# A change to a kernel

A Trainium2 kernel in Tile. Each change is traced through the code before it is run; then its result is given, and at the end why.

## The inputs

From the reference program:

~~~python
D_MODEL = 1024
BATCH = 1
SEQ = 1024
DEPTH = 2
CTX_LEN = 256
GRID_W = 64
NA_HEADS = 4
NA_HEAD_DIM = 64
NA_WIN_ROWS = 8
NA_WIN_COLS = 16
NA_QBLOCK_COLS = 16
NA_KBLOCK_COLS = 32
MLA_HEADS = 4
MLA_NOPE_DIM = 64
MLA_ROPE_DIM = 32
MLA_V_DIM = 64
MLA_Q_RANK = 256
MLA_KV_RANK = 128
MLA_QBLOCK = 128
CM_GROUPS = 4
CM_GROUP_DIM = 64
CM_CHUNK = 128
SC_WIDTH = 256
SC_TAPS = 3
NA_WIDTH = NA_HEADS * NA_HEAD_DIM
MLA_WIDTH = MLA_HEADS * MLA_V_DIM
CM_WIDTH = CM_GROUPS * CM_GROUP_DIM
D_MIX = NA_WIDTH + MLA_WIDTH + CM_WIDTH + SC_WIDTH
IN_SIZES = (NA_WIDTH, NA_WIDTH, NA_WIDTH, NA_WIDTH,
            MLA_Q_RANK, MLA_KV_RANK, MLA_ROPE_DIM, MLA_WIDTH,
            CM_WIDTH, CM_WIDTH, CM_WIDTH,
            SC_WIDTH, SC_WIDTH, SC_WIDTH, SC_WIDTH)
D_IN = sum(IN_SIZES)
IN_SPLIT_POINTS = tuple(int(s) for s in np.cumsum(IN_SIZES)[:-1])
ROPE_BASE = 10000.0
NORM_EPS = 1e-6
NEG_INF = -1e9
kernel_name = "hybrid_headgroup_diffusion_block"
def setup_inputs(seed: int = 0) -> dict:
    key = jax.random.key(seed)
    ks = jax.random.split(key, 24)
    f32 = jnp.float32
    def nrm(k, shape, scale):
        return jax.random.normal(k, shape, f32) * scale
    return {
        "x": nrm(ks[0], (BATCH, SEQ, D_MODEL), 1.0),
        "c": nrm(ks[1], (BATCH, D_MODEL), 1.0),
        "ctx": nrm(ks[2], (BATCH, CTX_LEN, D_MODEL), 1.0),
        "c_ctx": nrm(ks[3], (D_MODEL,), 1.0),
        "norm_g": 1.0 + nrm(ks[4], (DEPTH, D_MODEL), 0.02),
        "w_mod": nrm(ks[5], (DEPTH, D_MODEL, 3 * D_MODEL), 0.5 * D_MODEL ** -0.5),
        "b_mod": nrm(ks[6], (DEPTH, 3 * D_MODEL), 0.01),
        "w_in": nrm(ks[7], (DEPTH, D_MODEL, D_IN), D_MODEL ** -0.5),
        "na_rpb": nrm(ks[8], (DEPTH, NA_HEADS, 2 * NA_WIN_ROWS - 1, 2 * NA_WIN_COLS - 1), 0.1),
        "mla_qn_g": 1.0 + nrm(ks[9], (DEPTH, MLA_Q_RANK), 0.02),
        "mla_w_uq": nrm(ks[10], (DEPTH, MLA_Q_RANK, MLA_HEADS * (MLA_NOPE_DIM + MLA_ROPE_DIM)), MLA_Q_RANK ** -0.5),
        "mla_kvn_g": 1.0 + nrm(ks[11], (DEPTH, MLA_KV_RANK), 0.02),
        "mla_w_ukv": nrm(ks[12], (DEPTH, MLA_KV_RANK, MLA_HEADS * (MLA_NOPE_DIM + MLA_V_DIM)), MLA_KV_RANK ** -0.5),
        "cm_ln_g": 1.0 + nrm(ks[13], (DEPTH, CM_WIDTH), 0.02),
        "cm_w_s": nrm(ks[14], (DEPTH, CM_GROUPS, CM_CHUNK, CM_CHUNK), CM_CHUNK ** -0.5),
        "cm_b_s": 1.0 + nrm(ks[15], (DEPTH, CM_GROUPS, CM_CHUNK), 0.02),
        "sc_w": nrm(ks[16], (DEPTH, SC_TAPS, SC_WIDTH), SC_TAPS ** -0.5),
        "w_out": nrm(ks[17], (DEPTH, D_MIX, D_MODEL), D_MIX ** -0.5),
        "final_g": 1.0 + nrm(ks[18], (D_MODEL,), 0.02),
    }
def setup_inputs(seed=0):
    import zlib
    import numpy as np
    out = dict(_drawn_inputs(seed))
    spreads = {}
    factors = {'ctx': 4.721,
     'norm_g': 6.786,
     'b_mod': 5.656,
     'na_rpb': 64.0,
     'mla_qn_g': 45.49,
     'mla_w_uq': 4.696,
     'mla_kvn_g': 49.529,
     'cm_ln_g': 64.0,
     'cm_b_s': 64.0,
     'final_g': 8.28}
    for name, (base, spread) in spreads.items():
        noise = np.random.default_rng([zlib.crc32(name.encode()), seed]).standard_normal(out[name].shape)
        drawn = base * np.exp(spread * noise) if base else spread * noise
        out[name] = jnp.asarray(drawn.astype(out[name].dtype))
    for name, factor in factors.items():
        out[name] = (out[name] * factor).astype(out[name].dtype)
    return out
~~~

## The kernel

This version passes the check below. Parts that the changes do not touch are left out, as marked.

~~~python
from contextlib import ExitStack
import numpy as np
import concourse.bass as bass
import concourse.tile as tile
from concourse import mybir
from concourse.masks import make_identity
from concourse._compat import with_exitstack
F32 = mybir.dt.float32
F32R = mybir.dt.float32r
AF = mybir.ActivationFunctionType
ALU = mybir.AluOpType
AX = mybir.AxisListType
PSUM = bass.MemoryType.PSUM
DRAM = bass.MemoryType.DRAM
D = 1024
SEQ = 1024
CTX = 256
TOK = SEQ + CTX
DEPTH = 2
# ... lines 20 to 27 left out
KC = D // 128
CHUNKS = ((0, 512), (512, 512), (1024, 256))
# ... lines 30 to 36 left out
BLOCKS = ("cu0", "cu1", "cg0", "cg1", "dc0", "dh0", "db0", "dg0", "dc1", "dh1", "db1", "dg1",
          "ckv0", "cq0", "cq1", "ak0", "ak1", "aq0", "aq1", "bg0", "bg1", "ag0", "ag1")
KCS = (0, 8, 24, 32)
CLS = (0, 1, 1, 2)
V_NG, V_BM, V_QN, V_KV, V_LN, V_SC, V_FG = 0, 8, 32, 34, 35, 37, 43
NV = 51
def _rope_tables():
    nf = 8
    t = np.arange(SEQ)
# ... lines 46 to 51 left out
    c = np.stack([cos, cos], axis=2).reshape(SEQ, 32)
    s = np.stack([-sin, sin], axis=2).reshape(SEQ, 32)
# ... lines 54 to 56 left out
def _bias_index():
    out = np.empty((2, 3, 128, 384), np.int64)
    for half in range(2):
        for cls, cb in enumerate((0, 1, 3)):
            q = np.arange(128)
            r = 8 * half + q // 16
            qc = cb * 16 + q % 16
            i = np.arange(384) // 32
            j = np.arange(384) % 32
            kr = 4 * half + i
            kc = KCS[cb] + j
            rs = np.clip(r - 4, 0, 8)
            cs = np.clip(qc - 8, 0, 48)
            ok = ((kr[None] >= rs[:, None]) & (kr[None] < rs[:, None] + 8)
                  & (kc[None] >= cs[:, None]) & (kc[None] < cs[:, None] + 16))
            ri = kr[None] - r[:, None] + 7
            ci = np.clip(kc[None] - qc[:, None], -15, 15) + 15
            out[half, cls] = np.where(ok, ri * 31 + ci, 15 * 31)
    return out
@with_exitstack
def backbone(ctx: ExitStack, tc: tile.TileContext, a, yT, dbg=None):
    nc = tc.nc
    act, dve, pool, sp = nc.scalar, nc.vector, nc.gpsimd, nc.sync
    dbg = dbg or {}
    const = ctx.enter_context(tc.tile_pool(name="const", bufs=1))
    sb = ctx.enter_context(tc.tile_pool(name="sb", bufs=1))
# ... lines 83 to 96 stand in the diff
        elif len(shape) == 3:
            v = v.rearrange("p (a b c) -> p a b c", a=shape[0], b=shape[1])
        return v
    def PS(tag, shape):
        uid[0] += 1
        n = int(np.prod(shape))
        t = ps.tile([128, 512], F32, tag=tag, name=f"ps{tag}{uid[0]}", bufs={"b": 5, "t": 2, "v": 1}[tag])
        v = t[:, :n]
        if len(shape) == 2:
            v = v.rearrange("p (a b) -> p a b", a=shape[0])
        elif len(shape) == 3:
            v = v.rearrange("p (a b c) -> p a b c", a=shape[0], b=shape[1])
        return v
    def C(name, shape, dt=F32, bufs=1):
        uid[0] += 1
        return const.tile([128] + list(shape), dt, tag=name, name=f"{name}_{uid[0]}", bufs=bufs)
    def after(inst, prev):
        if prev is not None:
# ... lines 115 to 118 left out
    class Pe:
        chained, last = False, None
        def _next(self, m):
            if self.chained:
                after(m, self.last)
                self.last = m
            return m
        def matmul(self, *p, **k):
            return self._next(nc.tensor.matmul(*p, **k))
        def transpose(self, *p, **k):
            return self._next(nc.tensor.transpose(*p, **k))
        def chain(self, on):
            self.chained, self.last = on, None
    pe = Pe()
    def f(ap):
        return ap.bitcast(F32)
    def mm3(out, ops, prev=None):
        n = 3 * len(ops)
        i = 0
        last = None
        for lh, ll, rh, rl in ops:
            for l_, r_ in ((lh, rh), (lh, rl), (ll, rh)):
                m = pe.matmul(out, l_, r_, start=(i == 0), stop=(i == n - 1))
                if i == 0:
                    after(m, prev)
                last = m
                i += 1
        return last
    ident = C("ident", [128])
# ... lines 148 to 187 left out
    def sumsq_add(acc, kc, xa, tag="tmp"):
# ... lines 189 to 191 left out
        else:
            sq = T(tag, [512])
            act.activation(sq[:, :n], xa, AF.Square)
            dve.tensor_tensor(acc[:, :n], acc[:, :n], sq[:, :n], ALU.add)
    def stats_finish(acc, n, more=None):
        nt = n // 128
# ... lines 198 to 226 left out
    def mod_group(l, gi):
# ... lines 228 to 235 left out
        pc = PS("t", [2, 2])
# ... lines 237 to 246 left out
    def mod_group_dve(l, gi):
# ... lines 248 to 256 left out
        pc = T("s", [2, 2, 1])
        dve.tensor_tensor(pc[:, :, :nc_], part[:, :, :nc_, 0:1], part[:, :, :nc_, 1:2], ALU.add)
        mod_store(l, gi, pc[:, :, :, 0], nc_)
    def mod_store(l, gi, pc, nc_=2):
# ... lines 261 to 269 left out
    def split(hi, lo, raw, hi_eng="act", lo_eng="pool"):
        if hi_eng == "act":
            act.copy(hi, raw)
        elif hi_eng == "pool":
            pool.tensor_scalar(hi, raw, 1.0, None, ALU.mult)
        else:
            dve.tensor_copy(hi, raw)
        (pool if lo_eng == "pool" else dve).tensor_tensor(lo, raw, f(hi), ALU.subtract)
    def w_load(src):
        raw = T("wr", [1024])
        sp.dma_start(raw, src)
        return raw
    def w_block(src, scale=None, raw=None, **k):
        if raw is None:
            raw = w_load(src)
        hi, lo = T("wh", [1024], F32R), T("wl", [1024], F32R)
        if scale is None:
            split(hi, lo, raw, **k)
        else:
            act.activation(hi, raw, AF.Copy, scale=scale)
            dve.scalar_tensor_tensor(lo, raw, scale, f(hi), ALU.mult, ALU.subtract)
        return hi.rearrange("p (k n) -> p k n", k=8), lo.rearrange("p (k n) -> p k n", k=8)
    def w_tok(src, ncol, tags=("wh", "wl")):
        out = []
        for hf in range(2):
            th, tl = tags if hf else ("st", "st")
            hi, lo = T(th, [4, ncol], F32R), T(tl, [4, ncol], F32R)
            for q in range(2):
                raw = T("wr", [2, ncol])
                sp.dma_start(raw, src[hf][:, q * 2 * ncol:(q + 1) * 2 * ncol].rearrange("p (k n) -> p k n", k=2))
                split(hi[:, 2 * q:2 * q + 2, :], lo[:, 2 * q:2 * q + 2, :], raw)
            out.append((hi, lo))
        return lambda kc, hl: out[kc // 4][hl][:, kc % 4, :]
# ... lines 303 to 306 left out
        for kc in range(KC):
            h_one(m, c, kc, cond, n, bc, H)
    def h_one(m, c, kc, cond, n, bc, H):
        if c < 2:
            H[c, kc] = T("g", [2, 512], F32R)
            hi, lo = H[c, kc][:, 0, :], H[c, kc][:, 1, :]
        else:
# ... lines 314 to 316 left out
            hi, lo = t[:, kc % 2, 0, :], t[:, kc % 2, 1, :]
        xa = xap(kc, c)
        tmp = T("tmp", [512])[:, :n]
        dve.scalar_tensor_tensor(tmp, xa, m["A"][:, kc, cond:cond + 1], bc, ALU.mult, ALU.mult)
        act.activation(hi, tmp, AF.Identity, bias=m["B"][:, kc, cond:cond + 1])
# ... lines 322 to 324 left out
    def layer(l, H):
        last = l == DEPTH - 1
        v = vecs[l]
        def hap(c, kc, hl):
            if c < 2:
                return H[c, kc][:, hl, :]
            return H[c, kc - kc % 2][:, kc % 2, hl, :]
# ... lines 332 to 338 left out
        scr = {k: dr.tile(s, F32, name=f"scr_{k}{l}", tag=f"scr_{k}{l}") for k, s in
# ... lines 340 to 342 left out
        def map_(fc, c):
            if c < 2:
                if (fc, c) not in M:
                    M[fc, c] = T("x", [512])
                return M[fc, c]
            if (fc // 2, 2) not in M:
                M[fc // 2, 2] = T("x", [2, 256])
            return M[fc // 2, 2][:, fc % 2, :]
        all_chunks = (0, 1, 2) if not last else (0, 1)
        def proj(name, chunks, evac, scale=None):
            b_ = BLOCKS.index(name)
            hi, lo = w_block(a["wtb"][l, b_], scale, first_raw.get((l, b_)))
            for c in chunks:
                p = PS("b", [CHUNKS[c][1]])
                mm3(p, [(hi[:, kc, :], lo[:, kc, :], hap(c, kc, 0), hap(c, kc, 1)) for kc in range(KC)])
                evac(c, p)
            if fillers:
                fillers.pop(0)()
        def gate(c, p, fc):
            n = CHUNKS[c][1]
            sg = T("tmp", [512])[:, :n]
            act.activation(sg, p, AF.Silu)
            m = map_(fc, c)
            pool.tensor_tensor(m, m, sg, ALU.mult)
# ... lines 367 to 370 left out
        def cu(c):
            for j, (hi, lo) in enumerate(cuw):
                p = PS("b", [CHUNKS[c][1]])
                mm3(p, [(hi[:, kc, :], lo[:, kc, :], hap(c, kc, 0), hap(c, kc, 1)) for kc in range(KC)])
                act.activation(map_(4 + j, c), p, AF.Gelu)
        vns = {}
        def cv_tokens(c):
            nt = CHUNKS[c][1] // 128
            vns[c] = T("g", [nt, 4, 64])
            for i in range(nt):
                t = c * 4 + i
                p = PS("b", [256])
                mm3(p, [(htok(t, kc, 0), htok(t, kc, 1), wcv(kc, 0), wcv(kc, 1)) for kc in range(KC)])
                gv = T("v1", [4, 64])
# ... lines 385 to 392 left out
                dve.tensor_scalar(ve, mv[:, :, 1], EPS, None, ALU.add)
                r = rstd_of(ve, 4)
                for g in range(4):
                    dve.tensor_scalar(vns[c][:, i, g, :], gv[:, g, :], mv[:, g, 0:1], r[:, g:g + 1],
                                      ALU.subtract, ALU.mult)
        def cv_gate(c):
            nt = CHUNKS[c][1] // 128
            for j in range(2):
                sgp = PS("b", [nt, 128])
                for i in range(nt):
                    for g in (2 * j, 2 * j + 1):
                        pe.matmul(sgp[(g % 2) * 64:(g % 2) * 64 + 64, i, :], vns[c][:, i, g, :], wsT[:, g, :],
                                  start=True, stop=True)
                t2 = T("tmp", [nt, 128])
                dve.scalar_tensor_tensor(t2, sgp, v[:, V_LN + j:V_LN + j + 1],
                                         bs[:, j, :].unsqueeze(1).to_broadcast([128, nt, 128]), ALU.mult, ALU.add)
                m = map_(4 + j, c).rearrange("p (t n) -> p t n", n=128)
                pool.tensor_tensor(m, m, t2, ALU.mult)
        if l == 0:
            for c in all_chunks:
                cu(c)
            for _ in range(2):
                fillers.pop(0)()
        wcv = early.get(l) or w_tok(a["wcv"][l], 256)
        for c in all_chunks:
            if l > 0:
                cu(c)
# ... lines 420 to 470 stand in the diff
            sq = T("tmp", [512])[:, :n]
            act.activation(sq, p, AF.Square)
            raw = T("tmp", [512])[:, :n]
            act.activation(raw, p, AF.Copy, scale=v[:, V_KV:V_KV + 1])
            pss = PS("t", [nt, 2])
            for i in range(nt):
                pe.matmul(pss[:, i, :], sq[:, i * 128:(i + 1) * 128], ones, start=True, stop=True)
            ve = T("s", [nt])
            dve.tensor_scalar(ve, pss[:, :, 0], 1.0 / 128, EPS, ALU.mult, ALU.add)
            pb = bcast_rows(rstd_of(ve, nt), nt)
            dve.tensor_tensor(raw, raw, pb, ALU.mult)
            st = T("st", [2, 512], F32R)[:, :, :n]
# ... lines 483 to 505 stand in the diff
            for c in all_chunks:
                nt = CHUNKS[c][1] // 128
                pss = PS("t", [nt, 2])
                for i in range(nt):
                    pe.matmul(pss[:, i, :], cqsq[c][:, i * 128:(i + 1) * 128], ones, start=True, stop=True)
                dve.tensor_scalar(ve[:, c * 4:c * 4 + nt], pss[:, :, 0], 1.0 / 256, EPS, ALU.mult, ALU.add)
            r = rstd_of(ve, nq)
            sm = float(np.float32(96) ** np.float32(-0.5))
            dve.tensor_scalar(rq[:, 0, :nq], r, sm, None, ALU.mult)
            dve.tensor_scalar(rq[:, 1, :nq], r, -sm, None, ALU.mult)
        def k_evac(c, p, j):
            o, n = CHUNKS[c]
            st = T("st", [2, 512], F32R)[:, :, :n]
# ... lines 519 to 526 stand in the diff
                s0 = st[:, 0, :].rearrange("p (b r n) -> p b r n", b=4, r=8)
                s1 = st[:, 1, :].rearrange("p (b r n) -> p b r n", b=4, r=8)
            else:
                pv_, s0, s1 = p, st[:, 0, :], st[:, 1, :]
# ... lines 531 to 572 stand in the diff
            sp.dma_start(raw, a["wuq"][l])
            hi, lo = T("wr", [2, 512], F32R), T("wr", [2, 512], F32R)
            for k in range(2):
                s_ = v[:, V_QN + k:V_QN + k + 1]
                act.activation(hi[:, k, :], raw[:, k * 512:(k + 1) * 512], AF.Copy, scale=s_)
                dve.scalar_tensor_tensor(lo[:, k, :], raw[:, k * 512:(k + 1) * 512], s_, f(hi[:, k, :]),
                                         ALU.mult, ALU.subtract)
            up["q"] = hi, lo
            raw = T("st", [512])
            sp.dma_start(raw, a["wukv"][l])
            t = T("g", [2, 512], F32R)
            split(t[:, 0, :], t[:, 1, :], raw)
            up["k"] = t[:, 0, :], t[:, 1, :]
            for c in (2, 0, 1):
                o, n = CHUNKS[c]
                ck[c] = T("g", [2, n], F32R)
                pool.dma_start(ck[c], scr["ck"][:, :, o:o + n].rearrange("h p n -> p h n"))
            for c in (0, 1) if last else (2, 0, 1):
                o, n = CHUNKS[c]
                if c == 2:
                    t = T("g", [2, 2, n], F32R)
                for j in range(2):
                    cq[c, j] = t[:, j] if c == 2 else T("g", [2, n], F32R)
                    pool.dma_start(cq[c, j], scr["cq"][:, j * 128:(j + 1) * 128, o:o + n].rearrange("h p n -> p h n"))
        ev = [0]
        def evac(dst, src):
            ev[0] += 1
            if ev[0] % 2 == 0:
                dve.tensor_copy(dst, src)
            else:
                act.copy(dst, src)
        def row_sums(rs, nq_):
            ssum = T("s", [nq_, 2, 1])
            dve.tensor_reduce(ssum, rs, AX.X, ALU.add)
            rc = T("s", [nq_, 2, 1])
            dve.reciprocal(rc, ssum)
            rb = T("tmp", [nq_, 2, 64])
            dve.tensor_copy(rb, rc.to_broadcast([128, nq_, 2, 64]))
            return rb
        def normalise(rb, nq_, m_view, pv, shape3=None):
            pb = PS("t", [nq_ * 128])
            for q in range(nq_):
                pe.transpose(pb[:, q * 128:(q + 1) * 128], rb[:, q].rearrange("p h n -> p (h n)"), ident)
            g = T("tmp", [nq_ * 128])
            gv = g if shape3 is None else g.rearrange(shape3[0], **shape3[1])
            pbv = pb if shape3 is None else pb.rearrange(shape3[0], **shape3[1])
# ... lines 619 to 622 left out
        def mla_keys(pair):
# ... lines 624 to 626 left out
            for c in (2, 0, 1):
                o, n = CHUNKS[c]
                p = PS("b", [n])
                s_ = slice(pair * 128, pair * 128 + 128)
# ... lines 631 to 639 left out
        def mla_values():
            ukh, ukl = up["k"]
            for c in range(3):
                nt = CHUNKS[c][1] // 128
                vt = T("g", [nt, 256])
                for i in range(0, nt, 2):
                    p = PS("b", [2, 256])
                    prev = None
                    for k in range(2):
                        s_ = slice((i + k) * 128, (i + k + 1) * 128)
# ... lines 650 to 652 left out
        class Mla:
            def __init__(self, pair, q0, cidx, keys):
                self.pair, self.q0, self.cidx, self.keys = pair, q0, cidx, keys
                self.o = q0 - CHUNKS[cidx][0]
                self.ks = [8, 9] + (list(range(8)) if len(keys) > 1 else [])
                self.P, self.pts = {}, {}
            def prep(self):
# ... lines 660 to 665 left out
                for h in range(2):
                    s_ = slice((2 * pair + h) * 128, (2 * pair + h + 1) * 128)
# ... lines 668 to 678 left out
            def scores(self, h, t):
# ... lines 680 to 682 left out
                st = {}
                def product(i):
                    c = keys[i]
                    K, Q = Ks[self.pair], self.Q
                    if i == 0:
                        st["mx"], st["sps"] = T("s", [len(keys)]), []
                    s_ = PS("b", [CHUNKS[c][1]])
                    mm3(s_, [(Q[:, 0, h, qs], Q[:, 1, h, qs], K[h, c][:, 0, :], K[h, c][:, 1, :])])
                    dve.reduce_max(st["mx"][:, i:i + 1], s_, AX.X)
                    st["sps"].append(s_)
                    if i + 1 == len(keys):
                        softmax()
                def softmax():
# ... lines 696 to 703 left out
                    pc = T("pc", [256])
# ... lines 705 to 712 left out
            def transpose(self, n):
                kk = self.ks[n]
                pt_ = PS("t", [2, 256])
                for h in range(2):
                    for t in range(2):
                        pe.transpose(pt_[:, h, t * 128:(t + 1) * 128], self.P[h, t, kk], ident)
                self.pts[n] = T("pt", [2, 256])
                evac(self.pts[n], pt_)
            def values(self, n):
# ... lines 722 to 724 left out
                for h in range(2):
                    hh = 2 * self.pair + h
# ... lines 727 to 756 left out
        class Na:
            groups = {}
            def __init__(self, half, pair, cb):
                self.half, self.pair, self.cb = half, pair, cb
                self.PT = {}
            def group(self):
                k = (self.half, self.pair)
                if k not in self.groups:
                    qd = []
                    for h in range(2):
                        hh = 2 * self.pair + h
# ... lines 768 to 775 left out
            def prep(self):
                if self.cb == 2:
                    self.bt = na_units[na_units.index(self) - 1].bt
                    return
                self.bt = T("st", [2, 384])
                sp.dma_start(self.bt, a["nab"][l, 2 * self.pair:2 * self.pair + 2, self.half, CLS[self.cb]]
                             .rearrange("h p n -> p h n"))
            def scores(self):
                half, pair, cb = self.half, self.pair, self.cb
                qs = slice(cb * 128, cb * 128 + 128)
                st = {}
# ... lines 787 to 800 left out
                def context():
                    g = self.group()
                    qd, rs, mx, pl, pc = g["qd"], g["rs"], st["mx"], self.pl, self.pc
                    s_ = PS("b", [2, 256])
# ... lines 805 to 820 left out
            def transpose(self, n):
                js = self.jobs[n]
                pt_ = PS("t", [len(js), 128])
                for k, (i, h) in enumerate(js):
                    src = (self.pl[:, h, i * 128:i * 128 + 128] if i < 3
                           else self.pc[h][:, (i - 3) * 128:(i - 2) * 128])
                    pe.transpose(pt_[:, k, :], src, ident)
                self.PT[n] = T("pt", [len(js), 128])
                evac(self.PT[n], pt_)
            def values(self, n):
# ... lines 831 to 834 left out
                for k, (i, h) in enumerate(self.jobs[n]):
                    hh = 2 * self.pair + h
# ... lines 837 to 860 left out
        class Both:
            def __init__(self, small, large):
                self.small, self.large = small, large
            def prep(self):
                self.small.prep()
                self.large.prep()
# ... lines 867 to 877 left out
        class NaCtx:
            def __init__(self, pair):
                self.pair = pair
                self.P = {}
            def prep(self):
                self.qd = T("st", [2, 2, 256], F32R)
                for hl in range(2):
                    for dup in range(2):
                        pool.dma_start(self.qd[dup * 64:dup * 64 + 64, hl],
                                       scr["q"][hl, self.pair * 128:self.pair * 128 + 128, 1024:1280]
                                       .rearrange("(h p) n -> p h n", p=64))
                self.rs = T("s", [2, 2, 1])
            def scores(self, t):
                s_ = PS("b", [2, 256])
# ... lines 892 to 901 left out
                pc = [T("pc", [256]) for _ in range(2)]
# ... lines 903 to 908 left out
            def steps(self):
                pts = {}
                def transpose(kk):
                    pt_ = PS("t", [2, 256])
                    for h in range(2):
                        for t in range(2):
                            pe.transpose(pt_[:, h, t * 128:(t + 1) * 128], self.P[t][h][:, kk * 128:(kk + 1) * 128],
                                         ident)
                    pts[kk] = T("pt", [2, 256])
                    evac(pts[kk], pt_)
                def first():
                    transpose(0)
                    transpose(1)
                def second():
                    pv = PS("v", [256])
                    for kk in range(2):
                        for h in range(2):
                            hh = 2 * self.pair + h
# ... lines 927 to 948 left out
        def out_block(fb, chunks, w=None, **k):
            hi, lo = w or w_block(a["wout"][l, fb], **k)
            rows = slice(fb * 128, fb * 128 + 128)
            for key in chunks:
# ... lines 953 to 971 left out
                if not last and c < 2:
                    sp.dma_start(x1[rows, o:o + n], xa)
                if key == (1, 256, 256) and fb == 7:
                    more[key] = T("tmp", [512])
# ... lines 976 to 978 left out
                if last:
                    act.activation(xa, xa, AF.Copy, scale=v[:, V_FG + fb:V_FG + fb + 1])
        def finish(key):
            c, s0, n = key
            bc = stats_finish(accs[key], n, more.get(key))
            if not last:
                make_h(l + 1, c, bc, Hn)
                return
            o = CHUNKS[c][0] + s0
            if n == 256:
                for i in range(4):
                    xa = xs[i, key]
                    (pool if i == 0 else dve).tensor_tensor(xa, xa, bc.unsqueeze(1).to_broadcast([128, 2, n]), ALU.mult)
                    (sp, act)[i % 2].dma_start(yT[i * 256:i * 256 + 256, o:o + n].rearrange("(k p) n -> p k n", p=128), xa)
                return
            for fb in range(8):
                xa = x[fb, c]
                (pool if fb % 3 == 2 else dve).tensor_tensor(xa, xa, bc, ALU.mult)
                sp.dma_start(yT[fb * 128:fb * 128 + 128, o:o + n], xa)
        na_units = [Na(half, pair, cb) for half in range(2) for pair in range(2) for cb in range(4)]
        units = []
        for pair in range(2):
            for qb in range(4):
                un = Mla(pair, qb * 256, qb // 2, (0, 1, 2))
                units.append(Both(Mla(pair, 1024, 2, (2,)), un) if qb == 0 and not last else un)
        n0 = len(units)
        units += na_units if last else [Both(NaCtx(i), un) if i < 2 else un for i, un in enumerate(na_units)]
        k0 = (0, 0, 512)
        fetch = {"kc": na_ctx_keys, "vc": na_ctx_values}
        for i in range(4):
            fetch[f"k{i}"] = lambda i=i: na_keys(i)
            fetch[f"v{i}"] = lambda i=i: na_values(i)
            fetch[f"q{i}"] = na_units[4 * i].group
        before = {}
        for at, names in LOADS:
            before.setdefault(n0 + at, []).extend(fetch[n] for n in names.split())
        behind = {na_units[5]: [lambda: merged(0, FCS[:4])], na_units[6]: [lambda: merged(0, FCS[4:6])],
                  na_units[7]: [lambda: merged(0, FCS[6:7])], na_units[8]: [lambda: merged(0, FCS[7:])]}
        for fb in range(8):
# ... lines 1018 to 1030 stand in the diff
            if u + 1 < len(units):
                ps_.insert(len(ps_) // 2 if u + 1 < n0 else 0, units[u + 1].prep)
            queue += ps_
            ends.append(len(queue))
        ahead = [min(e + LEAD + 1, ends[-1]) if u + 1 < n0 else ends[min(u + 1, len(units) - 1)]
                 for u, e in enumerate(ends)] + [ends[-1]]
        at = 0
        def scores_to(n):
            nonlocal at
            while at < n:
# ... lines 1041 to 1043 left out
        mla_values()
        mla_keys(1)
        pe.chain(True)
        for u, un in enumerate(units):
            for fn in before.get(u, []):
                fn()
            scores_to(ahead[u])
            steps = un.steps()
            for k, step in enumerate(steps):
# ... lines 1053 to 1058 stand in the diff
            ks2 = [(1, 0, 512), (2, 0, 256)]
            for fb in range(8):
                out_block(fb, ks2, lo_eng="dve")
                if fb == 0:
                    finish(k0)
                if fb == EARLY:
                    early[l + 1] = w_tok(a["wcv"][l + 1], 256, ("g", "g"))
            for k in ks2:
                finish(k)
        else:
            ws = {fb: (T("g", [1024], F32R), T("g", [1024], F32R)) for fb in range(8)}
            raws = [T(("wr", "wh", "wl")[fb % 3], [1024]) for fb in range(8)]
            for fb in range(8):
                sp.dma_start(raws[fb], a["wout"][l, fb])
            for i in range(2):
                k = (1, 256 * i, 256)
                for fb in range(8):
                    if i == 0:
                        split(*ws[fb], raws[fb], lo_eng="dve" if fb % 2 == 0 else "pool")
                    out_block(fb, [k], [t.rearrange("p (k n) -> p k n", k=8) for t in ws[fb]])
                    if fb == 0:
                        finish(k0 if i == 0 else (1, 0, 256))
            finish((1, 256, 256))
        return Hn
    layer_vecs(0)
    bcs = []
    def x_stats(c):
        n = CHUNKS[c][1]
        acc = T("pt", [512])
        for kc in range(KC):
            sumsq_add(acc, kc, xap(kc, c), "pt")
# ... lines 1090 to 1095 stand in the diff
            load_x(i)
        elif kind == "m":
            mod_load(0, i)
        elif kind == "w":
            raws[0, i] = w_load(a["wtb"][0, i])
        elif kind == "s":
            x_stats(i)
        elif kind == "g":
            mod_group(0, i)
# ... lines 1105 to 1110 stand in the diff
    tabc = C("tabc", [1])
    sp.dma_start(tabc, a["tabc"])
    cond_rows()
    x1 = dr.tile([D, SEQ], F32, name="x1", tag="x1")
    layer_vecs(1)
    todo_mod = [(0, gi) for gi in range(8, 12)] + [(1, gi) for gi in range(12)]
    def mod_filler(i):
        if i > 0:
            mod_group_dve(*todo_mod[i - 1])
# ... lines 1120 to 1122 left out
    for l in range(DEPTH):
        H = layer(l, H)
def _layout(i):
# ... lines 1126 to 1133 left out
    for l in range(DEPTH):
# ... lines 1135 to 1139 left out
        for j in range(2):
            vec[l, :, V_SC + 3 * j:V_SC + 3 * j + 3] = i["sc_w"][l][:, j * 128:(j + 1) * 128].T
# ... lines 1142 to 1198 left out
~~~

## The check

Each version is built for the chip and then run in the instruction-level simulator with its race detector on. The run must end, and the outputs must be finite and agree with the reference within bounds. A version can fail by a data race, a semaphore race, a deadlock, NaN or inf, wrong values, a read of memory that it has not written, or a refusal by the build. The simulator fills memory that was never written with NaN and refuses most reads of bytes that still belong to an earlier tile. Tile gives a tile its slot at its first write; tiles of one tag take their slots in the order in which the code first writes them, while other ready work may be reordered; a deadlock over slots is found when the kernel is built.

## Change 1, to the kernel above

~~~diff
--- before.py
+++ after.py
@@ -83,14 +83,24 @@
     ps = ctx.enter_context(tc.tile_pool(name="ps", bufs=1, space=PSUM))
     dr = ctx.enter_context(tc.tile_pool(name="dr", bufs=1, space=DRAM))
     uid = [0]
-    BUFS = {"x": 20, "g": 24, "wr": 2, "wh": 2, "wl": 2, "st": 2, "tmp": 6, "pt": 6, "v1": 3, "pc": 8, "s": 12}
+    home = {}
+    class Phase:
+        def __init__(self, name, tags):
+            self.cm, self.tags = tc.tile_pool(name=name, bufs=1, reuse_waits="tile"), tags
+            p = self.cm.__enter__()
+            home.update({t: p for t in tags})
+        def close(self):
+            for t in self.tags:
+                del home[t]
+            self.cm.__exit__(None, None, None)
+    BUFS = {"x": 20, "g": 24, "wr": 2, "wh": 2, "wl": 2, "st": 2, "tmp": 6, "pt": 6, "v1": 3, "pc": 8, "s": 12, "o": 4}
     SIZE = {"x": 512, "g": 1024, "wr": 1024, "wh": 1152, "wl": 1152, "st": 1152, "tmp": 512, "pt": 512,
-            "v1": 256, "pc": 256, "s": 40}
+            "v1": 256, "pc": 256, "s": 40, "o": 1024}
     def T(tag, shape, dt=F32):
         uid[0] += 1
         n = int(np.prod(shape))
         assert n <= SIZE[tag], (tag, shape)
-        t = sb.tile([128, SIZE[tag]], dt, tag=tag, name=f"{tag}{uid[0]}", bufs=BUFS[tag])
+        t = home.get(tag, sb).tile([128, SIZE[tag]], dt, tag=tag, name=f"{tag}{uid[0]}", bufs=BUFS[tag])
         v = t[:, :n]
         if len(shape) == 2:
             v = v.rearrange("p (a b) -> p a b", a=shape[0])
@@ -420,51 +430,22 @@
             cv_tokens(c)
             if c > 0:
                 cv_gate(c - 1)
-        cv_tail = [lambda: cv_gate(all_chunks[-1])]
-        for j in range(2):
-            proj(f"cg{j}", all_chunks, lambda c, p: gate(c, p, 4 + j))
-            while cv_tail:
-                cv_tail.pop()()
-        for j in range(2):
-            fc = 6 + j
-            w = [v[:, V_SC + 3 * j + i:V_SC + 3 * j + i + 1] for i in range(3)]
-            proj(f"dc{j}", all_chunks, lambda c, p: act.copy(map_(fc, c), p))
-            zl = T("g", [1024])
-            zc = None if last else T("tmp", [256])
-            def conv_in(c, p):
-                z = zl[:, c * 512:(c + 1) * 512] if c < 2 else zc
-                dve.tensor_tensor(z, p, map_(fc, c), ALU.mult)
-            proj(f"dh{j}", all_chunks, conv_in)
-            for c in all_chunks:
-                n = CHUNKS[c][1]
-                o, z, zn = (c * 512, zl, 1024) if c < 2 else (0, zc, 256)
-                m = map_(fc, c)
-                pool.tensor_scalar(m, z[:, o:o + n], w[1], None, ALU.mult)
-                s = 1 if o == 0 else 0
-                dve.scalar_tensor_tensor(m[:, s:], z[:, o + s - 1:o + n - 1], w[0], m[:, s:], ALU.mult, ALU.add)
-                e = n - 1 if o + n == zn else n
-                dve.scalar_tensor_tensor(m[:, :e], z[:, o + 1:o + 1 + e], w[2], m[:, :e], ALU.mult, ALU.add)
-            def mulb(c, p):
-                m = map_(fc, c)
-                dve.tensor_tensor(m, p, m, ALU.mult)
-            proj(f"db{j}", all_chunks, mulb)
-            proj(f"dg{j}", all_chunks, lambda c, p: gate(c, p, fc))
         def spill(dst, src):
             sp.dma_start(dst, src)
-        wav = w_tok(a["wav"][l], 288)
         KR = T("tmp", [10, 32])
         tabt = T("tmp", [2, 8, 32])
         sp.dma_start(tabt, a["tabt"])
-        for t in range(10):
+        def av_tile(t, wav):
             p = PS("b", [288])
             mm3(p, [(htok(t, kc, 0), htok(t, kc, 1), wav(kc, 0), wav(kc, 1)) for kc in range(KC)])
             sv = T("v1", [256])
             act.copy(sv, p[:, :256])
             spill(scr["v"][t * 128:(t + 1) * 128, :], sv)
             dve.tensor_copy(KR[:, t, :], p[:, 256:288])
-        for cb in range(4):
-            spill(scr["vw"][cb].rearrange("(r c) n -> r c n", c=32),
-                  scr["v"][:SEQ, :].rearrange("(r c) n -> r c n", c=64)[:, KCS[cb]:KCS[cb] + 32, :])
+        def av_windows():
+            for cb in range(4):
+                spill(scr["vw"][cb].rearrange("(r c) n -> r c n", c=32),
+                      scr["v"][:SEQ, :].rearrange("(r c) n -> r c n", c=64)[:, KCS[cb]:KCS[cb] + 32, :])
         def ckv_evac(c, p):
             o, n = CHUNKS[c]
             nt = n // 128
@@ -483,23 +464,20 @@
             act.copy(st[:, 0, :], raw)
             dve.tensor_tensor(st[:, 1, :], raw, f(st[:, 0, :]), ALU.subtract)
             spill(scr["ck"][:, :, o:o + n].rearrange("h p n -> p h n"), f(st))
-        proj("ckv0", (0, 1, 2), ckv_evac)
         rq = C("rq", [2, 10], bufs=2)
         def cq_evac(c, p, j):
             o, n = CHUNKS[c]
-            sq = T("tmp" if j else "x", [512])[:, :n]
-            if j == 0:
-                cqsq[c] = sq
+            second = c in cqsq
+            sq = T("tmp" if second else "x", [512])[:, :n]
+            cqsq.setdefault(c, sq)
             act.activation(sq, p, AF.Square)
             st = T("st", [2, 512], F32R)[:, :, :n]
             act.copy(st[:, 0, :], p)
             dve.tensor_tensor(st[:, 1, :], p, f(st[:, 0, :]), ALU.subtract)
             spill(scr["cq"][:, j * 128:(j + 1) * 128, o:o + n].rearrange("h p n -> p h n"), f(st))
-            if j:
+            if second:
                 pool.tensor_tensor(cqsq[c], cqsq[c], sq, ALU.add)
         cqsq = {}
-        for j in range(2):
-            proj(f"cq{j}", all_chunks, lambda c, p: cq_evac(c, p, j))
         def cq_stats():
             nq = 8 if last else 10
             ve = T("s", [10])[:, :nq]
@@ -519,8 +497,11 @@
             act.copy(st[:, 0, :], p)
             dve.tensor_tensor(st[:, 1, :], p, f(st[:, 0, :]), ALU.subtract)
             spill(scr["k"][:, j * 128:(j + 1) * 128, o:o + n].rearrange("h p n -> p h n"), f(st))
-        def q_evac(c, p, j):
+        def q_evac(c, p, j, scale=1.0):
             o, n = CHUNKS[c]
+            if scale != 1.0:
+                p, raw = T("tmp", [512]), p
+                act.activation(p, raw, AF.Copy, scale=scale)
             st = T("st", [2, 512], F32R)[:, :, :n]
             if c < 2:
                 pv_ = p.rearrange("p (r b n) -> p b r n", r=8, b=4)
@@ -531,42 +512,206 @@
             act.copy(s0, pv_)
             dve.tensor_tensor(s1, pv_, f(s0), ALU.subtract)
             spill(scr["q"][:, j * 128:(j + 1) * 128, o:o + n].rearrange("h p n -> p h n"), f(st))
-        KRd = T("g", [8, 128])
-        KRc = T("tmp", [2, 128])
-        krt = T("tmp", [2, 8, 32])
-        k5 = KR[:, 0:8, :].rearrange("p t (a h n) -> p (t a) h n", a=2, h=2)
-        s5 = tabt[:, 1, :, :].rearrange("p t (a h n) -> p (t a) h n", a=2, h=2)
-        d5 = krt[:, 1, :, :].rearrange("p t (a h n) -> p (t a) h n", a=2, h=2)
-        pool.tensor_tensor(krt[:, 0, :, :], KR[:, 0:8, :], tabt[:, 0, :, :], ALU.mult)
-        for hh in range(2):
-            pool.tensor_tensor(d5[:, :, hh, :], k5[:, :, 1 - hh, :], s5[:, :, hh, :], ALU.mult)
-        for i in range(4):
-            pool.tensor_tensor(KRd[:, :, i * 32:(i + 1) * 32], krt[:, 0, :, :], krt[:, 1, :, :], ALU.add)
-            pool.tensor_copy(KRc[:, :, i * 32:(i + 1) * 32], KR[:, 8:10, :])
-        for j in range(2):
-            proj(f"ak{j}", (0, 1, 2), lambda c, p: k_evac(c, p, j))
-            if j == 0:
-                cq_stats()
-        for c in range(3):
-            o, n = CHUNKS[c]
-            nt = n // 128
-            pk = PS("t", [nt, 128])
-            for i in range(nt):
-                pe.transpose(pk[:, i, :], KRd[:, c * 4 + i, :] if c < 2 else KRc[:, i, :], ident)
-            st = T("st", [2, 512], F32R)[:, :, :n]
-            act.copy(st[64:128, 0, :], pk[64:128])
-            dve.tensor_tensor(st[64:128, 1, :], pk[64:128], f(st[64:128, 0, :]), ALU.subtract)
-            spill(scr["kr"][:, :, o:o + n].rearrange("h p n -> p h n"), f(st[64:128]))
-        for j in range(2):
-            proj(f"aq{j}", all_chunks, lambda c, p: q_evac(c, p, j), scale=0.125)
-        for j in range(2):
-            proj(f"bg{j}", all_chunks, lambda c, p: act.activation(map_(2 + j, c), p, AF.Silu))
-        agw = [w_block(a["wtb"][l, BLOCKS.index(f"ag{j}")]) for j in range(2)]
+        def kr_rotate():
+            KRd = [T("x", [4, 128]) for _ in range(2)]
+            KRc = T("tmp", [2, 128])
+            krt = T("tmp", [2, 8, 32])
+            k5 = KR[:, 0:8, :].rearrange("p t (a h n) -> p (t a) h n", a=2, h=2)
+            s5 = tabt[:, 1, :, :].rearrange("p t (a h n) -> p (t a) h n", a=2, h=2)
+            d5 = krt[:, 1, :, :].rearrange("p t (a h n) -> p (t a) h n", a=2, h=2)
+            pool.tensor_tensor(krt[:, 0, :, :], KR[:, 0:8, :], tabt[:, 0, :, :], ALU.mult)
+            for hh in range(2):
+                pool.tensor_tensor(d5[:, :, hh, :], k5[:, :, 1 - hh, :], s5[:, :, hh, :], ALU.mult)
+            for i in range(4):
+                for c in range(2):
+                    pool.tensor_tensor(KRd[c][:, :, i * 32:(i + 1) * 32], krt[:, 0, 4 * c:4 * c + 4, :],
+                                       krt[:, 1, 4 * c:4 * c + 4, :], ALU.add)
+                pool.tensor_copy(KRc[:, :, i * 32:(i + 1) * 32], KR[:, 8:10, :])
+            return KRd, KRc
+        def kr_transpose(KRd, KRc):
+            for c in range(3):
+                o, n = CHUNKS[c]
+                nt = n // 128
+                pk = PS("t", [nt, 128])
+                for i in range(nt):
+                    pe.transpose(pk[:, i, :], KRd[c][:, i, :] if c < 2 else KRc[:, i, :], ident)
+                st = T("st", [2, 512], F32R)[:, :, :n]
+                act.copy(st[64:128, 0, :], pk[64:128])
+                dve.tensor_tensor(st[64:128, 1, :], pk[64:128], f(st[64:128, 0, :]), ALU.subtract)
+                spill(scr["kr"][:, :, o:o + n].rearrange("h p n -> p h n"), f(st[64:128]))
+        nop = [0]
+        def w_op(raw):
+            t = T(("wh", "wl")[nop[0] % 2], [2, 512], F32R)
+            nop[0] += 1
+            split(t[:, 0, :], t[:, 1, :], raw)
+            return t.rearrange("p h (k n) -> p h k n", k=4)
+        R = {}
+        def right_sums(i):
+            t = {}
+            for k, (c, kc) in enumerate(((0, i), (1, i), (1, i + 4), (0, i + 4))):
+                t[k] = T("x", [512])
+                (pool if k == 3 else dve).tensor_tensor(t[k], f(H[c, kc][:, 0, :]), f(H[c, kc][:, 1, :]), ALU.add)
+            R["11", i], R["21", i], R["22", i] = H[0, i], H[0, i + 4], H[1, i + 4]
+            for name, o, p_, q_ in (("1", 0, 1, 0), ("3", 1, 2, 1), ("2", 2, 2, 0), ("4", 3, 3, 2)):
+                dve.tensor_tensor(t[o], t[p_], t[q_], ALU.subtract)
+                r = R[name, i] = T("o" if i < 2 and name in "23" else "g", [2, 512], F32R)
+                split(r[:, 0, :], r[:, 1, :], t[o], lo_eng="dve" if name in "12" else "pool")
+        def product(p, w, name, first=True):
+            n = 0
+            for i in range(4):
+                r = R[name, i]
+                for wl_, rl_ in ((0, 0), (0, 1), (1, 0)):
+                    pe.matmul(p, w[:, wl_, i, :], r[:, rl_, :], start=first and n == 0, stop=n == 11,
+                              skip_group_check=True)
+                    n += 1
+        def proj2(base, evac, mid=None):
+            r = {}
+            for j in range(2):
+                for k in range(2):
+                    r[j, k] = T("x", [512])
+                    sp.dma_start(r[j, k], a["wtb"][l, BLOCKS.index(f"{base}{j}")][:, k * 512:(k + 1) * 512])
+            q = T("wr", [2, 512])
+            a11, a12 = w_op(r[0, 0]), w_op(r[0, 1])
+            dve.tensor_tensor(q[:, 1, :], r[0, 0], r[1, 0], ALU.subtract)
+            dve.tensor_tensor(r[1, 0], r[1, 0], r[1, 1], ALU.add)
+            dve.tensor_tensor(q[:, 0, :], r[1, 0], r[0, 0], ALU.subtract)
+            dve.tensor_tensor(r[0, 1], r[0, 1], q[:, 0, :], ALU.subtract)
+            s2, s1 = w_op(q[:, 0, :]), w_op(r[1, 0])
+            x_, y_ = PS("b", [512]), PS("b", [512])
+            product(x_, a11, "11")
+            m1 = T("tmp", [512])
+            act.copy(m1, x_)
+            product(y_, a12, "21")
+            dve.tensor_tensor(m1, y_, m1, ALU.add)
+            evac(0, m1, 0)
+            s3 = w_op(q[:, 1, :])
+            product(x_, s2, "2", False)
+            u2 = T("tmp", [512])
+            act.copy(u2, x_)
+            s4 = w_op(r[0, 1])
+            z_ = PS("b", [512])
+            product(z_, s1, "1")
+            z5 = T("tmp", [512])
+            dve.tensor_copy(z5, z_)
+            if mid is not None:
+                mid()
+            a22 = w_op(r[1, 1])
+            product(x_, s3, "3", False)
+            dve.tensor_tensor(z5, x_, z5, ALU.add)
+            evac(1, z5, 1)
+            product(z_, s4, "22", False)
+            dve.tensor_tensor(u2, z_, u2, ALU.add)
+            evac(1, u2, 0)
+            product(x_, a22, "4", False)
+            evac(0, x_, 1)
+        def block_c(name, c, evac):
+            hi, lo = w_block(a["wtb"][l, BLOCKS.index(name)])
+            p = PS("b", [CHUNKS[c][1]])
+            mm3(p, [(hi[:, kc, :], lo[:, kc, :], hap(c, kc, 0), hap(c, kc, 1)) for kc in range(KC)])
+            evac(c, p)
+        def standard():
+            cv_tail = [lambda: cv_gate(all_chunks[-1])]
+            for j in range(2):
+                proj(f"cg{j}", all_chunks, lambda c, p: gate(c, p, 4 + j))
+                while cv_tail:
+                    cv_tail.pop()()
+            for j in range(2):
+                fc = 6 + j
+                w = [v[:, V_SC + 3 * j + i:V_SC + 3 * j + i + 1] for i in range(3)]
+                proj(f"dc{j}", all_chunks, lambda c, p: act.copy(map_(fc, c), p))
+                zl = T("g", [1024])
+                zc = None if last else T("tmp", [256])
+                def conv_in(c, p):
+                    z = zl[:, c * 512:(c + 1) * 512] if c < 2 else zc
+                    dve.tensor_tensor(z, p, map_(fc, c), ALU.mult)
+                proj(f"dh{j}", all_chunks, conv_in)
+                for c in all_chunks:
+                    n = CHUNKS[c][1]
+                    o, z, zn = (c * 512, zl, 1024) if c < 2 else (0, zc, 256)
+                    m = map_(fc, c)
+                    pool.tensor_scalar(m, z[:, o:o + n], w[1], None, ALU.mult)
+                    s = 1 if o == 0 else 0
+                    dve.scalar_tensor_tensor(m[:, s:], z[:, o + s - 1:o + n - 1], w[0], m[:, s:], ALU.mult, ALU.add)
+                    e = n - 1 if o + n == zn else n
+                    dve.scalar_tensor_tensor(m[:, :e], z[:, o + 1:o + 1 + e], w[2], m[:, :e], ALU.mult, ALU.add)
+                def mulb(c, p):
+                    m = map_(fc, c)
+                    dve.tensor_tensor(m, p, m, ALU.mult)
+                proj(f"db{j}", all_chunks, mulb)
+                proj(f"dg{j}", all_chunks, lambda c, p: gate(c, p, fc))
+            wav = w_tok(a["wav"][l], 288)
+            for t in range(10):
+                av_tile(t, wav)
+            av_windows()
+            proj("ckv0", (0, 1, 2), ckv_evac)
+            for j in range(2):
+                proj(f"cq{j}", all_chunks, lambda c, p: cq_evac(c, p, j))
+            kr = kr_rotate()
+            for j in range(2):
+                proj(f"ak{j}", (0, 1, 2), lambda c, p: k_evac(c, p, j))
+                if j == 0:
+                    cq_stats()
+            kr_transpose(*kr)
+            for j in range(2):
+                proj(f"aq{j}", all_chunks, lambda c, p: q_evac(c, p, j), scale=0.125)
+            for j in range(2):
+                proj(f"bg{j}", all_chunks, lambda c, p: act.activation(map_(2 + j, c), p, AF.Silu))
+        def paired():
+            right_sums(0)
+            right_sums(1)
+            cv_gate(1)
+            proj("ckv0", (2, 1, 0), ckv_evac)
+            for j in range(2):
+                block_c(f"ak{j}", 2, lambda c, p: k_evac(c, p, j))
+            wav = w_tok(a["wav"][l], 288)
+            for t in (8, 9, 4, 5, 6, 7):
+                av_tile(t, wav)
+            right_sums(2)
+            right_sums(3)
+            for t in range(4):
+                av_tile(t, wav)
+            av_windows()
+            kr = kr_rotate()
+            proj2("cg", lambda c, p, j: gate(c, p, 4 + j))
+            kr_transpose(*kr)
+            proj2("dc", lambda c, p, j: act.copy(map_(6 + j, c), p))
+            z = {}
+            def conv_in(c, p, j):
+                z[j, c] = T("x", [512])
+                dve.tensor_tensor(z[j, c], p, map_(6 + j, c), ALU.mult)
+            proj2("dh", conv_in)
+            for j in range(2):
+                w = [v[:, V_SC + 3 * j + i:V_SC + 3 * j + i + 1] for i in range(3)]
+                for c in range(2):
+                    m = map_(6 + j, c)
+                    pool.tensor_scalar(m, z[j, c], w[1], None, ALU.mult)
+                    for d, s_, k in ((m[:, 1:], z[j, c][:, :511], 0), (m[:, :511], z[j, c][:, 1:], 2),
+                                     (m[:, 0:1], z[j, 0][:, 511:], 0) if c else (m[:, 511:], z[j, 1][:, 0:1], 2)):
+                        dve.scalar_tensor_tensor(d, s_, w[k], d, ALU.mult, ALU.add)
+            def mulb(c, p, j):
+                m = map_(6 + j, c)
+                dve.tensor_tensor(m, p, m, ALU.mult)
+            proj2("db", mulb)
+            proj2("dg", lambda c, p, j: gate(c, p, 6 + j))
+            proj2("cq", cq_evac)
+            proj2("ak", k_evac)
+            cq_stats()
+            proj2("aq", lambda c, p, j: q_evac(c, p, j, 0.125))
+            proj2("bg", lambda c, p, j: act.activation(map_(2 + j, c), p, AF.Silu))
+        agw = []
+        def ag_weights():
+            agw.extend(w_block(a["wtb"][l, BLOCKS.index(f"ag{j}")]) for j in range(2))
         def ag(c):
             for j, (hi, lo) in enumerate(agw):
                 p = PS("b", [CHUNKS[c][1]])
                 mm3(p, [(hi[:, kc, :], lo[:, kc, :], hap(c, kc, 0), hap(c, kc, 1)) for kc in range(KC)])
                 act.activation(map_(j, c), p, AF.Silu)
+        if last:
+            ph = Phase("prj", ("o",))
+            paired()
+        else:
+            standard()
+            ag_weights()
         ck, cq, up = {}, {}, {}
         def mla_load():
             raw = T("st", [1024])
@@ -1018,13 +1163,16 @@
             behind.setdefault(na_units[8 + fb], []).append(lambda fb=fb: out_block(fb, [k0], hi_eng="pool"))
         order = (0, 1) if last else (2, 0, 1)
         if last:
-            mla_load()
-        for c in order[:-1]:
-            ag(c)
-            if c == 2:
-                mla_load()
-        units[0].prep()
-        ag(order[-1])
+            proj2("ag", lambda c, p, j: act.activation(map_(j, c), p, AF.Silu), lambda: (mla_load(), units[0].prep()))
+            ph.close()
+        else:
+            for c in order[:-1]:
+                ag(c)
+                if c == 2:
+                    mla_load()
+            units[0].prep()
+            ag(order[-1])
+        ph = Phase("att", ("pt", "pc"))
         queue, ends = [], []
         for u, un in enumerate(units):
             ps_ = un.pieces()
@@ -1053,6 +1201,7 @@
                 step()
                 scores_to(ahead[u] + (ahead[u + 1] - ahead[u]) * (k + 1) // len(steps))
         pe.chain(False)
+        ph.close()
         merged(1)
         if not last:
             merged(2, range(8))
@@ -1090,6 +1239,7 @@
         bcs.append(stats_finish(acc, n))
     H = {}
     raws = {}
+    ph = Phase("begin", ("pt",))
     for op in STARTUP:
         kind, i = op[0], int(op[1])
         if kind == "x":
@@ -1105,6 +1255,7 @@
         else:
             for c in map(int, op[2:]):
                 h_one(mod[0], c, i, 0 if c < 2 else 1, CHUNKS[c][1], bcs[c], H)
+    ph.close()
     first_raw = raws
     tab = C("tab", [1024])
     sp.dma_start(tab, a["tab"])
~~~

### Trace

1. Hunks in order.
 - `T` draws from `home.get(tag, sb)`. `Phase` opens and closes a pool for named tags. A new tag `"o"` has 4 slots of 1024 fp32.
 - The projection code moves into `standard()`. `KR` and `tabt` (`tmp`) are named earlier, and `av_tile` and `av_windows` become functions.
 - `cq_evac` picks its tile by `c in cqsq`, and `q_evac` gains `scale`.
 - `KRd` moves from one `g` tile to two `x` tiles. `w_op`, `right_sums`, `product`, `proj2`, `block_c` and `paired` are new, touching `x`, `g`, `o`, `wr`, `wh`, `wl`, `tmp` and PSUM `b`.
 - The last layer's `ag` goes through `proj2`, with `mla_load` and a prep in its middle.
 - Phases `att` (`pt`, `pc`) and `begin` (`pt`) are opened and closed.

2. Is the seven-product algebra right? Let A11=`r[0,0]`, A12=`r[0,1]`, A21=`r[1,0]`, A22=`r[1,1]` (output block, K half). Let B11=H[0,i], B21=H[0,i+4], B12=H[1,i], B22=H[1,i+4].
 - `right_sums` fills t0=B11, t1=B12, t2=B22, t3=B21. The loop runs "1": t0=B12−B11; "3": t1=B22−B12; "2": t2=B22−t0; "4": t3=B21−t2. No operand is overwritten before its last use.
 - Left side: `q[:,1]`=A11−A21, `r[1,0]`=A21+A22=S1, `q[:,0]`=S1−A11=S2, `r[0,1]`=A12−S2=S4. `a12` is split from `r[0,1]` before that overwrite, an ordering that Tile records.
 - x_=A11·B11, and `m1` plus y_ gives chunk 0, block 0. x_ gains S2·"2", copied to u2, then S3·"3"; with z5=S1·"1" it gives A21·B12+A22·B22, `evac(1, z5, 1)`. z_ gains S4·B22, and with u2 gives `evac(1, u2, 0)`. x_ gains A22·(B21−T2), giving `evac(0, x_, 1)`.
 All four labels agree with the products.

3. Does PSUM accumulate as intended? `start=first and n == 0` is true only for the first of the 12 matmuls into x_, y_ or z_; the later groups into x_ and z_ pass `False`. Per the Trainium skill's PSUM page, a matmul without the first flag adds where the written bit is set, and ScalarE or VectorE accesses do not alter the bits. Other tiles sit in their own banks. `act.copy(u2, x_)` comes before the next write to x_, a write-after-read that Tile tracks. The sums carry on correctly.

4. Are weight slices right? `[:, k*512:(k+1)*512]` is kc 0–3 or 4–7 of 128 columns each; `w_op` views it as (h k n), and `w[:, wl_, i, :]` meets `R[name, i]`. H tiles are `[2,512]`, so `r[:, rl_, :]` fits them as well as the new tiles.

5. Can `g` (24 slots) deadlock? H holds 16 for chunks 0 and 1. Chunk 2 has 4 tiles by `hap`'s index; their tag is in left-out lines, so take `g`.
 - Before `paired`, `vns[1]` adds 1: 21. `right_sums(0)` and `(1)` send "2" and "3" to `o` (exactly 4) and "1" and "4" to `g`: 25, one too many. Which event frees one? `cv_gate(1)` reads `vns[1]` through PE matmuls that need no R tile, and it writes no `g`, so it is ready work that may go ahead. The last R tile then gets that slot.
 - `right_sums(2)` adds 4 to 24 and needs chunk 2's four. Their readers (`ckv0`, `block_c`, tiles 8 and 9) all precede it.
 - `right_sums(3)` adds 4 more. H[1,0..3] are read by the adds at each `right_sums` head, `ckv0` and tiles 4–7, all earlier, and never stored in R. Total: 12 H + 12 R = 24. It fits exactly.
 - At `mid` in `ag`, "11", "21" and "1" and two tiles of "2" are finished: 14 free. `mla_load` takes 1 + 3 + 4 = 8.

6. Can `x` (20 slots) deadlock? `right_sums`: 4 maps and transient fours. `cg`: 4 maps + 2 `KRd` + 4 weights. `dh`: 8 maps + 4 z + 4 weights = 16. `cq` and `ak`: 8 + 2 `cqsq` + 4. `bg`: 8 + 4 weights + 4 maps. `ag`: 12 + 4 weights + 4 maps = 20. The weights are first written before the new maps, and bg's weights are finished by then. Layer 0 uses 10 maps + 3 + 2 at `kr_rotate`, besides the `crow` tiles of `cond_rows` still in use there, and reaches 20 at `ag`.

7. `st`, `wr`, `wh`, `wl` (2 each)? `wav` holds both `st` slots and one each of `wh` and `wl` until tile 3. Between its load and that tile stand `right_sums` (x, g) and `av_tile` (`v1`): no `st`. In `proj2` the order wh, wl, wh, wl, wh, wl, wh makes `s3` wait for the A11 product, `s4` for A12 and `a22` for S2, each issued earlier. `up["q"]` takes both `wr` slots at `mid`; `q` was last read by `s3`'s split, before that.

8. `tmp` (6)? `KR`, `tabt`, `KRc`, `krt` make 4 in `kr_rotate`. During `cg`, `KRc`, `m1`, `u2`, `z5` and a silu tile make 5 at most. At `mid`, u2 and z5 leave 4 for the prep, whose lines are left out. In `b` (5 banks), x_ and z_ leave 3.

9. Evacuation details. In `cq_evac` chunk 1 arrives with j=1 first; `second` is false, so `cqsq[1]` takes the `x` tile and j=0 adds. In `q_evac` the scale now applies to the output, and 0.125 is a power of two. `dve.tensor_tensor(m1, y_, m1)` has one PSUM input, and the new Pool operands are all SBUF, so both meet the engine rules.

10. Convolution: bulk taps cover 1..511 and 0..510. The edge for c=1 adds z[j,0][511]·w0 at column 0, and for c=0 z[j,1][0]·w2 at column 511; the sequence's outer ends get nothing, as in the old `e` and `s`. All four z tiles exist before m is overwritten.

11. Phases. `pt` in `x_stats` falls within `begin`. Every printed `pt` or `pc` in attention falls within `att`, opened before `mla_values`. `o` is last read in `proj2("ag")`, before `ph.close()`. The tag of `accs` is left out; were it `pt`, a tile would outlive its pool, but no printed line shows this. The pools do not overlap in time: 12, 16 and 20 KiB stand where `sb` earlier kept 20 KiB for `pt` and `pc`.

12. Weighing: nothing printed fails. The riskiest access is the 25th `g` tile in `right_sums(1)`, closed by `cv_gate(1)` releasing `vns[1]` without needing any R tile. Remaining doubt lies in left-out lines (accumulator tags, prep) and in rounding of the differences, which the hi/lo pairs keep small. The forecast is a pass.

Verdict before the run: it passes the check (chance of passing: 80 in 100).

### Result

The version passed the check. It also gave the right result on a Trainium2 chip.

## Why change 1 passed

A near version deadlocked:

~~~text
DeadlockException: Deadlock detected!
Tile wr2246_10977 (needed by I-10984, InstTensorTensor from kernel.py::575) is waiting for a slot of tag 'wr' of pool 'sb' (bufs=2); all of that tag's slots are held by wr2231_10944, wr2232_10945.
Tile g2260_11060 (needed by I-11067, InstDMACopy from kernel.py::783) is waiting for a slot of tag 'g' of pool 'sb' (bufs=24); all of that tag's slots are held by g1789_8270, g1791_8275, g1793_8280, g1795_8285, g1909_8916, g1912_8928, g1917_8940, g1920_8952, g1992_9413, g1993_9417, g1994_9421, g1995_9425, g2000_9437, g2001_9441, g2002_9445, g2003_9449, g2234_10952, g2235_10955, g2236_10957, g2237_10959, g2238_10961, g2239_10963, g2240_10965, g2241_10967.
[cut]
~~~

From that version to this one:

~~~diff
--- before.py
+++ after.py
@@ -1164,6 +1164,5 @@
         order = (0, 1) if last else (2, 0, 1)
         if last:
-            mla_load()
-            proj2("ag", lambda c, p, j: act.activation(map_(j, c), p, AF.Silu), units[0].prep)
+            proj2("ag", lambda c, p, j: act.activation(map_(j, c), p, AF.Silu), lambda: (mla_load(), units[0].prep()))
             ph.close()
         else:
~~~

The easiest place to break is the `wr` order around `mla_load`. `up["q"] = hi, lo` keeps both `wr` slots for later `Mla` work, and `proj2` needs one for `q = T("wr", [2, 512])`. By the build rule given with the check, tiles of one tag are first written in code order. Passing `lambda: (mla_load(), units[0].prep())` as `mid` puts `hi` and `lo` behind `q`, after `s3 = w_op(q[:, 1, :])`, the last read of `q`.

The near version called `mla_load()` first. Its message has `wr2246` waiting while `wr2231` and `wr2232` hold both slots. Names fit: `hi`, `lo`; then `st2233`, eight `g` tiles 2234 to 2241, four `x` tiles 2242 to 2245, and `q`. The blocked `InstTensorTensor` is likely the `q[:, 1, :]` subtract.

`a11` and `a12` do not need `q`, so the "11" and "21" products could still run and free eight `g` tiles. Sixteen remained: likely four of H, eight of R "1" and "4", four of "2" and "3". With the eight from `mla_load` that is 24, so `g2260` waits too, likely as a consequence. At `mid`, 14 `g` slots are free in order and `mla_load` takes 8.

The trace in hindsight. The forecast was right. Step 7 decided it, with "`q` was last read by `s3`'s split, before that"; step 5 gave the matching `g` count, 14 free against 8. Recounted: 21 + 4 = 25 before `vns[1]` is released, 12 + 12 = 24 in the end, `x` 12 + 4 + 4 = 20. One detail of step 7 is not true of every call: `nop` is never reset and each `proj2` makes seven `w_op` calls, so every second call, the tenth and last ("ag") among them, starts with `wl`. The two tags only swap places, so the waits that the step names still hold.

Step 12 ranked the 25th `g` tile as the riskiest, while the near run broke on `wr`. Step 5's tag for chunk 2, step 8's prep and step 11's accumulators rested on left-out lines. The pass shows that none of these, nor the rounding of the differences, fails the check; the chunk 2 tag itself stays unprinted.

To carry over. When a helper that leaves long-lived tiles in a two-slot tag is moved next to code that uses the same tag briefly, check that the brief tile is first written and last read before the long-lived ones are first written.
